# A change to a kernel

A Trainium2 kernel in Tile. Each change is traced through the code before it is run; then its result is given, and at the end why.

## The inputs

From the reference program:

~~~python
D_MODEL = 1024
BATCH = 1
SEQ = 256
DEPTH = 2
N_A = DEPTH // 2
N_B = DEPTH - N_A
MEM_LEN = 256
MEM_HEADS = 4
MEM_DH = D_MODEL // (2 * MEM_HEADS)
MEM_WIDTH = MEM_HEADS * MEM_DH
GLA_HEADS = 4
GLA_DV = D_MODEL // (2 * GLA_HEADS)
GLA_DK = GLA_DV // 2
GLA_QK = GLA_HEADS * GLA_DK
GLA_V = GLA_HEADS * GLA_DV
GLA_RANK = 16
GLA_TAU = 16.0
GLA_CHUNK = 64
NSA_HEADS = 8
NSA_GROUPS = 2
NSA_HPG = NSA_HEADS // NSA_GROUPS
NSA_DH = D_MODEL // (2 * NSA_HEADS)
NSA_WIDTH = NSA_HEADS * NSA_DH
KV_WIDTH = NSA_GROUPS * NSA_DH
CMP_BLOCK = 32
CMP_STRIDE = 16
CMP_HIDDEN = 256
SEL_BLOCK = 64
SEL_TOPN = 16
WINDOW = 512
Q_BLOCK = 128
FFN_DIM = ((8 * D_MODEL // 3 + 127) // 128) * 128
CONV_WIDTH = 3
EPS = 1e-6
A_PROJ = 2 * GLA_QK + 2 * GLA_V + GLA_RANK + MEM_WIDTH
B_PROJ = NSA_WIDTH + 3 * NSA_HEADS + MEM_WIDTH
SHARED_KV_PROJ = 6 * KV_WIDTH
F32 = jnp.float32
DEPTH_2 = 1
CHUNK = 64
N_META = 16
D_MIX = D_MODEL
D_ATTN = D_MIX // 2
HEAD_DIM = 64
D_POOL = D_MIX - D_ATTN
def setup_inputs(seed=0):
    out = dict(first_inputs(seed))
    for name, value in second_inputs(seed + 1).items():
        if name != "x":
            out[name + "_2"] = value
    return out
def setup_inputs(seed=0):
    import zlib
    import numpy as np
    out = dict(_drawn_inputs(seed))
    spreads = {}
    factors = {'g_mem': 8.0,
     'conv_b': 7.468,
     'a_b_alpha': 8.0,
     'a_g_head': 5.127,
     'g_kv': 8.0,
     'pe_k': 8.0,
     'pe_v': 2.681,
     'q_norm_w_2': 6.156,
     'k_norm_w_2': 8.0}
    for name, (base, spread) in spreads.items():
        noise = np.random.default_rng([zlib.crc32(name.encode()), seed]).standard_normal(out[name].shape)
        drawn = base * np.exp(spread * noise) if base else spread * noise
        out[name] = __import__('jax').numpy.asarray(drawn.astype(out[name].dtype))
    for name, factor in factors.items():
        out[name] = (out[name] * factor).astype(out[name].dtype)
    return out
~~~

## The kernel

This version passes the check below. Parts that the changes do not touch are left out, as marked.

~~~python
import numpy as np
import concourse.bass as bass
import concourse.tile as tile
from concourse import mybir
FT = mybir.dt.float32
FR = mybir.dt.float32r
I32 = mybir.dt.int32
U8 = mybir.dt.uint8
AF = mybir.ActivationFunctionType
OP = mybir.AluOpType
AX = mybir.AxisListType
PSUM = bass.MemoryType.PSUM
D, T, KD, META, LT, FF, NF = 1024, 256, 8, 16, 272, 2816, 22
# ... lines 14 to 23 stand in the diff
    return _blk(name, l, [(c0, 128)])
def _half(name, l, c0):
    return [_blk(name, l, [(c0, 512)])]
def _down(name, l, m):
# ... lines 28 to 31 left out
FGC = _blk("w_in_2", 0, [(1536, 8), (-1, 24)])
def _bq(j):
    return _blk("b_w_in", 0, [(64 * j, 64), (64 * (4 + j), 64)])
VSW = _blk("w_kv", None, [(3 * 128, 128), (5 * 128, 128)])
def _consts():
    c = {}
# ... lines 38 to 44 stand in the diff
        j, t = i[:, None], i[None, :]
        same = j // (2 * s) == t // (2 * s)
        second = (t % (2 * s)) >= s
        mid = (t // (2 * s)) * 2 * s + s
        lv.append((same & np.where(second, (j >= mid) & (j <= t), (j > t) & (j < mid))).astype(np.float32))
        mk.append((same & (j < mid)).astype(np.float32)[:, np.flatnonzero(second[0])])
    mk.append(np.eye(128, dtype=np.float32))
    c["mlev"] = np.concatenate(lv, 1)
    c["mpre"] = (i[:, None] <= i[None, :]).astype(np.float32)
    c["gmask"] = np.concatenate(mk, 1)
    t, s = i[:, None] + 128, np.arange(256)[None, :]
    c["dist"] = np.where(t >= s, t - s, 3.0e38).astype(np.float32)
    bc = []
    for tt in range(2):
        t = i[:, None, None, None] + 128 * tt
        j, g, n = np.arange(4)[None, :, None, None], np.arange(2)[None, None, :, None], np.arange(16)[None, None, None, :]
        d = t - (16 * n + 31)
        slope = 2.0 ** -(4.0 * g + j + 1.0)
        bc.append(np.where((d >= 0) & (n < 15), -slope * d, NEG).astype(np.float32).reshape(128, 128))
    c["distc"] = np.concatenate(bc, 1)
    c["hmask"] = (i[:, None] // 16 == np.arange(8)[None, :]).astype(np.float32)
    r = np.zeros((128, 128), np.float32)
# ... lines 67 to 70 left out
    c["four"] = (i[:, None] % 32 == np.arange(32)[None, :]).astype(np.float32)
    r = np.zeros((128, 128), np.float32)
    r[:16] = np.tile(np.eye(16, dtype=np.float32), (1, 8))
# ... lines 74 to 79 left out
for _k, _v in CONST.items():
    COFF[_k] = (_o, _v.shape[1])
    _o += _v.shape[1]
NCONST = _o
VOFF, _o = {}, 0
for _k, _n in (("g_mix0", 8), ("g_mix1", 8), ("g_ffn0", 8), ("g_ffn1", 8), ("g_mem0", 8), ("g_mem1", 8), ("g_kv", 8),
               ("g_final", 8), ("norm1", 8), ("norm2", 8), ("conv_w0", 66), ("conv_w1", 66), ("conv_b0", 22),
               ("conv_b1", 22), ("g_head", 1), ("qn", 1), ("kn", 1), ("pool_scale", 4), ("b_fg", 1), ("pe_k", 16),
# ... lines 88 to 91 left out
class Ev:
    def __init__(self):
        self.t = None
class Slots:
    def __init__(self, tiles):
        self.free = [(0.0, i, t) for i, t in enumerate(tiles)]
# ... lines 98 to 104 stand in the diff
LNEXP, EXPTANH, SILU = "natural_log_exp_and_others", "exp_and_others", "silu_and_others"
TABLES = {"Exp": (LNEXP, EXPTANH), "Ln": (LNEXP,), "Silu": (SILU,), "Tanh": (EXPTANH,)}
LOAD, TICK = 1.3, 3.4
HOP = {"P": 0.2, "V": 0.13, "S": 0.17, "G": 0.17, "D": 0.1}
class Sched:
    def __init__(self, nc):
        self.nc, self.exp_set = nc, LNEXP
        self.at = dict.fromkeys("PVSGD", 0.0)
        self.threads, self.now, self.hop, self.n, self.table, self.busy = [], 0.0, 0.0, 0, None, {}
    def spawn(self, gen, prio=5):
        th = Thread(gen, prio, self.now + self.hop, self.n)
        self.n += 1
        self.threads.append(th)
        self.threads.sort(key=lambda x: (x.prio, x.n))
        self._advance(th, None)
        return th.done
    def set(self, ev):
        ev.t = self.now + self.hop
    def give(self, slots, tile):
        slots.free.append((self.now + self.hop, self.n, tile))
        self.n += 1
    def _advance(self, th, value):
        keep = self.now, self.hop
# ... lines 128 to 135 stand in the diff
            self.threads.remove(th)
        self.now, self.hop = keep
    def _settle(self):
        moved = True
        while moved:
            moved = False
            for th in list(self.threads):
                it = th.item
                if it is None or isinstance(it, Op):
                    continue
                if isinstance(it, Slots):
                    if it.free:
                        best = min(it.free, key=lambda f: f[:2])
                        it.free.remove(best)
                        if best[0] > th.t:
                            th.t, th.eng = best[0], None
                        self._advance(th, best[2])
                        moved = True
                    continue
                evs = [it] if isinstance(it, Ev) else it
                if all(e.t is not None for e in evs):
                    last = max([e.t for e in evs], default=0.0)
                    if last > th.t:
                        th.t, th.eng = last, None
                    self._advance(th, None)
                    moved = True
    def tables(self, name):
# ... lines 163 to 168 stand in the diff
            dur *= 2
        left = dur
        while left > 0:
            n = min(left, (tick + 1) * TICK - start)
            self.busy[tick] = self.busy.get(tick, 0.0) + n * share
            left, start, tick = left - n, start + n, tick + 1
        return dur
    def run(self):
        while True:
            self._settle()
            best = None
            for th in self.threads:
# ... lines 181 to 200 stand in the diff
            self._advance(th, None)
def _n(ap):
    n = 1
    for s in ap.shape[1:]:
        n *= s
    return n
class Eng:
    def __init__(self, name, eng):
        self.name, self.eng = name, eng
    def __getattr__(self, op):
        f = getattr(self.eng, op)
        def make(out, *a, **k):
            n = _n(out)
            table = None
            if self.name == "S":
                if op == "activation":
                    func = str(a[1]).split(".")[-1]
                    table = func if func in TABLES else None
# ... lines 219 to 221 left out
            elif self.name == "V":
# ... lines 223 to 225 left out
                if op == "reciprocal":
# ... lines 227 to 232 left out
            return Op(self.name, d, lambda: f(out, *a, **k), table=table)
# ... lines 234 to 236 left out
        self.ev, self.uses, self.hi, self.lo = Ev(), 0, None, None
def _plan():
    s = _std
# ... lines 240 to 256 left out
def _chunks(plan):
    out, n, size = [], 0, 0
    for i, b in enumerate(plan):
# ... lines 260 to 280 left out
        self.sch, self.plan, self.dram, self.dma, self.V, self.S = sch, plan, dram, dma, V, S
# ... lines 282 to 333 left out
        self.ev = [Ev() for _ in range(n)]
def body(tc, io):
    from contextlib import ExitStack
    nc = tc.nc
    sch = Sched(nc)
    V, S, G = Eng("V", nc.vector), Eng("S", nc.scalar), Eng("G", nc.gpsimd)
    P = nc.tensor
    spawn, give = sch.spawn, sch.give
# ... lines 342 to 344 left out
    def slots(pl, n, shape, name, dt=FT):
        return Slots([pl.tile(shape, dt, name=f"{name}{i}") for i in range(n)])
    def dma(dst, src, q=None):
        n = _n(dst) * 4.0 * dst.shape[0]
        return Op("D", 0.05 + n / 370e3, lambda: (q or nc.sync).dma_start(dst, src), lat=2.0)
# ... lines 350 to 354 left out
    def pe(*calls, side=1):
        def fn():
            for o, a, b, s, e in calls:
                r = P.matmul(o, a, b, start=s, stop=e)
            return r
        cost = [mmcost(a, b) for _, a, b, _, _ in calls]
        op = Op("P", sum(cost) / side, fn)
        op.share = sum(c * a.shape[0] * _n(a) for c, (_, a, _, _, _) in zip(cost, calls)) / 16384.0 / op.dur
        op.n = len(calls)
        return op
    def tr(*calls):
        def fn():
            for o, a, b in calls:
                r = P.transpose(o, a, b)
            return r
        op = Op("P", 0.11 * len(calls), fn)
        op.share = calls[0][1].shape[0] * _n(calls[0][1]) / 16384.0
        op.n = len(calls)
        return op
    base = pool("base")
    W = Weights(sch, _plan(), io["w"], dma, V, S, slots(base, 2, [128, CHUNK], "wraw"),
                slots(base, NP, [128, PIECE], "whi", FR), slots(base, NP, [128, PIECE], "wlo", FR))
    sets = Slots([(base.tile([128, KD, LT], FR, name=f"xh{i}"), base.tile([128, KD, LT], FR, name=f"xl{i}"))
                  for i in range(2)])
    heads = (base.tile([128, KD, T], FR, name="ch"), base.tile([128, KD, T], FR, name="cl"))
    x = base.tile([128, KD, T], FT, name="x")
    mem = base.tile([128, KD, T], FT, name="mem")
    meta = base.tile([128, KD, META], FT, name="meta")
    vec = base.tile([128, NVEC], FT, name="vec")
    cst = base.tile([128, NCONST], FT, name="cst")
    sqs = slots(base, 3, [128, LT], "sqt")
    sums = slots(base, 3, [128, T], "sum")
    norms = Slots([(base.tile([128, 2], FT, name=f"nt{i}"), base.tile([128, T], FT, name=f"nb{i}")) for i in range(3)])
    tiny = slots(base, 12, [128, 32], "tiny")
# ... lines 389 to 394 stand in the diff
    def v3(t, a, n=None):
        n = n or 512 // a
        return t[:, :a * n].rearrange("p (a b) -> p a b", a=a)
    def C(name):
        o, n = COFF[name]
        return cst[:, o:o + n]
    def vcol(name, i=0):
        o, n = VOFF[name]
        return vec[:, o + i:o + i + 1]
    def vcols(name):
# ... lines 405 to 414 stand in the diff
            for i, (p, o, m) in enumerate(W.get(b)):
                kk = b[3] + i
                yield p.ev, st.ev[kk]
                wh, wl = p.hi[:, o:o + m], p.lo[:, o:o + m]
                xh, xl = cols(st.hi[:, kk, :]), cols(st.lo[:, kk, :])
                yield pe((ps, wh, xh, k == 0, False), (ps, wh, xl, False, False), (ps, wl, xh, False, k == n - 1))
                W.used(p)
                k += 1
    def mm3_tok(pss, blocks, st):
        n, k = sum(b[4] - b[3] for b in blocks), 0
        for b in blocks:
            for i, (p, o, m) in enumerate(W.get(b)):
# ... lines 427 to 436 left out
    def evac(ev, bank, *ops):
        def th():
            for o in ops:
                yield o
            give(acc, bank)
            sch.set(ev)
        spawn(th(), 2)
    def proj(b, st, nm, out, ev, scale=None, n=T, rb=None):
        bank = yield acc
        ps = bank[:sum(c for _, c in b[2]), :n]
        yield from mm3(ps, [b], st)
        p = out.shape[0]
        def th():
            yield nm.ev
            r = (nm.rb if rb is None else rb)[:p, :]
            if scale is None:
                yield V.tensor_mul(out, ps[:p, :], r)
            else:
                yield V.scalar_tensor_tensor(out, ps[:p, :], scale, r, op0=OP.mult, op1=OP.mult)
            give(acc, bank)
            sch.set(ev)
        spawn(th(), 2)
    def proj_tok(blocks, st, nm, outs, ev):
        bk = []
        for _ in range(2):
            b = yield acc
            bk.append(b)
        n = outs[0].shape[1]
        yield from mm3_tok([b[:, :n] for b in bk], blocks, st)
        def th():
            yield nm.ev
            for tt in range(2):
                yield S.activation(outs[tt], bk[tt][:, :n], AF.Copy, scale=nm.rt[:, tt:tt + 1])
                give(acc, bk[tt])
            sch.set(ev)
        spawn(th(), 2)
    def split(src, hi, lo):
        yield S.copy(hi, src)
        yield V.tensor_sub(lo, src, hi.bitcast(FT))
    def scaled_split(src, g, hi, lo):
        yield S.activation(hi, src, AF.Copy, scale=g)
        yield V.scalar_tensor_tensor(lo, src, g, hi.bitcast(FT), op0=OP.mult, op1=OP.subtract)
    def set_tile(src, g, st, m, after=(), cuts=((0, T, 0),)):
# ... lines 480 to 486 left out
        yield V.tensor_scalar(y.bitcast(I32), v.bitcast(I32), 1, None, op0=OP.logical_shift_right)
# ... lines 488 to 492 left out
    class Sum:
        def __init__(self, sq, n=T):
            self.sq, self.n, self.ev = sq, n, [Ev() for _ in range(KD)]
        def add(self, src, m, after=(), **kw):
# ... lines 497 to 509 left out
        bank = yield att
# ... lines 511 to 515 left out
        for tt in range(2):
            yield V.tensor_scalar(dg[:, tt, :], ident, rt[:, tt:tt + 1], None, op0=OP.mult)
        bank = yield att
        yield pe((bank[:, :256], ones, dg, True, True))
        give(diag, dg)
        for tt in range(2):
# ... lines 522 to 540 left out
    def residual(m, bank, sm, outs, after=()):
# ... lines 542 to 567 left out
    def mem_attend(mq, mq_ev, kT, k_ev, v, v_ev, st, ps_, pts):
# ... lines 569 to 587 left out
        def head(h):
            pT = yield pts
            evs = [Ev(), Ev()]
# ... lines 591 to 603 left out
    def ffn(l, fs, nm, ready, after, second=False):
        with tc.tile_pool(name=f"ffn{l}", bufs=1, reuse_waits="tile") as pl:
# ... lines 606 to 662 left out
    def load(ev, dst, src, prio=1):
# ... lines 664 to 671 left out
    def main():
# ... lines 673 to 681 left out
        sm = Sum(sq)
# ... lines 683 to 688 left out
        sch.exp_set = "natural_log_exp_and_others"
        with tc.tile_pool(name="gla", bufs=1, reuse_waits="tile") as pl:
            def t_(shape, name, dt=FT):
                return pl.tile(shape, dt, name=name)
# ... lines 693 to 746 left out
            at, ax = t_([128, 2, 2, 2, 128], "gat"), t_([128, 2, 2, 128], "gax")
# ... lines 748 to 828 left out
            def out_rows(tt):
# ... lines 830 to 836 left out
                for h in range(4):
                    calls.append((po[:, h, :], at[:, tt, h % 2, h // 2, :], v[:, tt, h * 128:h * 128 + 128], True, tt == 0))
                    if tt == 1:
                        calls.append((po[:, h, :], ax[:, h % 2, h // 2, :], v[:, 0, h * 128:h * 128 + 128], False, True))
                yield pe(*calls)
                on = (lt, la)[tt].rearrange("p a (b c) -> p (a b) c", c=128)
                for h in range(4):
                    yield S.activation(on[:, h, :], po[:, h, :], AF.Square, accum_out=ms[:, h:h + 1])
                yield V.tensor_scalar(ms[:, 0:4], ms[:, 0:4], 1.0 / 128.0, EPS, op0=OP.mult, op1=OP.add)
                yield from rsqrt(ms[:, 0:4], ro, ms[:, 8:12])
                yield V.tensor_mul(on, po, ro[:, :, None].to_broadcast([128, 4, 128]))
                give(att, bank)
                give(tiny, ms)
                bank = yield att
                pt = v3(bank, 4)
                yield tr(*[(pt[:, h, :], on[:, h, :], ident) for h in range(4)])
                yield silu_ev
                yield V.scalar_tensor_tensor(on, pt, vcol("g_head"), sr[:, :, c], op0=OP.mult, op1=OP.mult)
# ... lines 855 to 870 left out
            mq, mq_ev = t_([128, 4, T], "mq"), [Ev() for _ in range(4)]
            for h in range(4):
                yield from proj(_std("a_w_in", 0, 1552 + 128 * h), xs, nm, mq[:, h, :], mq_ev[h], mqscale)
# ... lines 874 to 877 left out
            e0, e1 = (yield e_), (yield e_)
            mkT, mv = e0.rearrange("p (a b) -> p a b", a=4), e1.rearrange("p (a b) -> p a b", a=2)
            mk_ev, mv_ev = [Ev() for _ in range(4)], Ev()
            mem_attend(mq, mq_ev, mkT, mk_ev, mv, mv_ev, heads_a, slots(pl, 3, [128, T], "mp"), slots(pl, 2, [128, 2, T], "mpT"))
# ... lines 882 to 889 left out
            yield [nm.ev]
        give(norms, nm.pair)
        fs, sq, nm = Set((yield sets)), (yield sums), Norm((yield norms))
        sm = Sum(sq)
# ... lines 894 to 902 stand in the diff
            b["sm"] = Sum(b["sq"])
        def after0(m, bank):
            residual(m, bank, ((b["sm"], {}),), ((b["ks"], vcol("g_kv", m), WHOLE), (b["qs"], vcol("g_mix1", m), WHOLE)))
# ... lines 906 to 914 stand in the diff
            def t_(shape, name, dt=FT):
                return pl.tile(shape, dt, name=name)
            ck2, ck2_ev = {n: t_([128, 2, 64], f"c{n}2") for n in "kv"}, Ev()
            cks = slots(pl, 2, [128, 4, 256], "ck1")
# ... lines 919 to 924 left out
            sv4, mkT = t_([128, 4, T], "sv4"), t_([128, 4, T], "mkT")
            mv = sv4.rearrange("p a b -> p (a b)").rearrange("p (a b) -> p a b", a=2)
            for i, n in enumerate("kv"):
                s0, s1, e0 = sv4[:, 2 * i, :], sv4[:, 2 * i + 1, :], Ev()
                src[n] = (s0, s1)
                yield from proj(_std("w_kv", None, 128 * i), ks, nm, s0, e0)
# ... lines 931 to 936 left out
            kbd, vbd, hT = t_([128, 32], "kbd"), t_([128, 8, 64], "vbd"), t_([128, 4, 32], "hT")
            vc, pcT = t_([32, 64], "vc"), t_([128, T], "pcT")
            cmp_ev, pc_ev, gate_ev, gates = Ev(), Ev(), Ev(), t_([128, 2, 24], "gates")
            q, q_ev = t_([128, 4, T], "nq"), [Ev() for _ in range(4)]
# ... lines 941 to 946 left out
            def ck_load(n, a, t):
                yield dma(t, io[f"w_c{n}1"][:, 4 * a:4 * a + 4, :])
                ck_box[n, a].append(t)
                sch.set(ck_box[n, a][0])
            spawn(ck_loads(), 3)
            def compress():
                flat, hq = t_([128, 16, 32], "flat"), t_([128, 2, 256], "hq")
                yield G.memset(flat, 0.0)
                for i, n in enumerate("kv"):
                    yield src_ev[n]
                    o = VOFF[f"pe_{n}"][0]
                    for half in range(2):
                        r = slice(half * 64, half * 64 + 64)
                        for g in range(2):
                            sv = src[n][0 if g == half else 1].rearrange("q (n r b) -> q r b n", r=8, b=2)
                            for jh in range(2):
                                yield V.tensor_add(flat[r, jh * 8:jh * 8 + 8, g * 16:g * 16 + 15], sv[r, :, half, jh:jh + 15],
                                                   vec[r, o + jh * 8:o + jh * 8 + 8, None].to_broadcast([64, 8, 15]))
                    sch.set(flat_ev[i])
                    pq = yield att
                    for a in range(4):
                        yield ck_box[n, a][0]
                        ck1 = ck_box[n, a][1]
                        yield pe(*[(pq[32 * b:32 * b + 32, :256], flat[:, 4 * b + a, :], ck1[:, b, :], a == 0, a == 3) for b in range(4)], side=4)
                        give(cks, ck1)
                    yield S.copy(hq[:, i, :], pq[:, :256])
# ... lines 973 to 1005 left out
                for tt in range(2):
                    bank = yield att
                    yield pe(*[(bank[:, j * 32:j * 32 + 32], q[:, j, tt * 128:tt * 128 + 128], kbd, True, True) for j in range(4)])
                    sc, mx = t_([128, 8, 16], f"csc{tt}"), t_([128, 8], f"cmx{tt}")
# ... lines 1010 to 1052 left out
            biases, p_, pTs = slots(pl, 4, [128, T], "nbias"), slots(pl, 4, [128, 2, T], "np"), [slots(pl, 6, [128, 2 * n, 128], f"npT{n}") for n in (1, 2)]
            pv_ev = [Ev() for _ in range(4)]
            def chain(j, g, tt, bias, pT, out):
# ... lines 1056 to 1062 left out
                mx, sm_ = t[:, 0:2], t[:, 2:4]
# ... lines 1064 to 1081 left out
                yield S.copy(pT[:, 0:2 * nk, :], pt)
                give(att, bank)
                sch.set(out)
            def heads_of(j):
# ... lines 1086 to 1088 left out
                bs, got, evs = [], {}, []
                for g in range(2):
                    b = yield biases
                    bs.append(b)
                    yield G.tensor_scalar(b, C("dist"), -2.0 ** -(4 * g + j + 1), None, op0=OP.mult)
                for tt in range(2):
                    for g in range(2):
                        got[g, tt] = yield pTs[tt]
                        evs.append(Ev())
                        spawn(chain(j, g, tt, bs[g], got[g, tt], evs[-1]), 3)
                yield evs
                for b in bs:
                    give(biases, b)
# ... lines 1102 to 1104 left out
                for tt in range(2):
                    nk, c = tt + 1, slice(tt * 128, tt * 128 + 128)
                    calls = [(po[g * 64:g * 64 + 64, c], vbd[:, 2 * j + g, :], pcT[:, c], True, False) for g in range(2)]
                    for b in range(2):
                        for k in range(nk):
                            for g in range(2):
                                calls.append((po[g * 64:g * 64 + 64, c], vsw[:, k, b * 128 + g * 64:b * 128 + g * 64 + 64],
                                              got[g, tt][:, b * nk + k, :], False, b == 1 and k == nk - 1))
                    yield pe(*calls, side=2)
# ... lines 1114 to 1121 left out
            mq, mq_ev = t_([128, 4, T], "mq"), [Ev() for _ in range(4)]
            for h in range(4):
                yield from proj(_std("b_w_in", 0, 536 + 128 * h), qs, nm, mq[:, h, :], mq_ev[h], mqscale)
# ... lines 1125 to 1129 left out
            mem_attend(mq, mq_ev, mkT, mk_ev, mv, mv_ev, heads_b, slots(pl, 2, [128, T], "mp"), slots(pl, 2, [128, 2, T], "mpT"))
# ... lines 1131 to 1137 left out
        give(norms, nm.pair)
        give(norms, nm_mem.pair)
        fs, sq, nm = Set((yield sets)), (yield sums), Norm((yield norms))
        sm = Sum(sq)
# ... lines 1142 to 1150 stand in the diff
            c["s4"], c["shh"] = Sum(c["sq4"]), Sum(c["sqh"])
            spawn(meta_rows(c["hs"]), 4)
        def meta_rows(hs):
            msq = yield tiny
            t = yield tiny
            for j in range(KD):
                yield S.activation(t[:, :META] if j else msq[:, :META], meta[:, j, :], AF.Square)
                if j:
                    yield V.tensor_add(msq[:, :META], msq[:, :META], t[:, :META])
                yield from scaled_split(meta[:, j, :], vcol("norm1", j), hs.hi[:, j, 128:144], hs.lo[:, j, 128:144])
            bank = yield att
            yield pe((bank[0:16, 0:1], msq[:, :META], ones[:, 0:1], True, True))
            yield V.tensor_scalar(t[0:16, 0:1], bank[0:16, 0:1], 1.0 / D, EPS, op0=OP.mult, op1=OP.add)
            yield from rsqrt(t[0:16, 0:1], t[0:16, 1:2], t[0:16, 2:3])
            yield V.tensor_scalar(msq[0:16, 0:16], ident[0:16, 0:16], t[0:16, 1:2], None, op0=OP.mult)
            yield pe((bank[:, 16:32], ones[0:16, :], msq[0:16, 0:16], True, True))
            yield S.copy(rb2[:, 128:144], bank[:, 16:32])
            give(att, bank)
            give(tiny, msq)
            give(tiny, t)
            sch.set(rm_ev)
        def after1(m, bank):
            residual(m, bank, ((c["s4"], {}), (c["shh"], {"scale": vcol("g_final", m)})),
# ... lines 1174 to 1183 stand in the diff
        def both_norms():
            yield s4.ev[KD - 1]
            a, b = (yield tiny), (yield tiny)
            yield from mean_tok(sq4, a[:, 0:2])
            give(sums, sq4)
            yield from rsqrt(a[:, 0:2], nm4.rt, a[:, 2:4])
            yield shh.ev[KD - 1]
            bank = yield att
            yield pe(*[(bank[:, tt:tt + 1], sqh[:, tt * 128:tt * 128 + 128], ones[:, 0:1], True, True) for tt in range(2)])
            give(sums, sqh)
            yield V.tensor_mul(b[:, 0:2], bank[:, 0:2], nm4.rt)
            give(att, bank)
            yield V.tensor_mul(b[:, 0:2], b[:, 0:2], nm4.rt)
            yield V.tensor_scalar(b[:, 0:2], b[:, 0:2], 1.0 / D, EPS, op0=OP.mult, op1=OP.add)
            yield from rsqrt(b[:, 0:2], a[:, 0:2], a[:, 2:4])
# ... lines 1199 to 1204 stand in the diff
            spawn(hidden(), 6)
        def hidden():
            yield from bcast_tok(nm4.rt, (nm4.rb[:, 0:128], nm4.rb[:, 128:256]))
            yield hs.ev
            for m in range(KD):
                yield V.scalar_tensor_tensor(x[:, m, :], x[:, m, :], vcol("g_final", m), nm4.rb, op0=OP.mult, op1=OP.mult)
# ... lines 1211 to 1219 stand in the diff
            def t_(shape, name, dt=FT):
                return pl.tile(shape, dt, name=name)
# ... lines 1222 to 1255 stand in the diff
                yield V.memset(one8, 1.0)
                yield f_ev
                yield S.activation(f1, f1, AF.Identity, bias=vec[0:8, VOFF["b_fg"][0]:VOFF["b_fg"][0] + 1])
                yield S.activation(f2, f1, AF.Abs)
                yield S.activation(f2, f2, AF.Exp, scale=-1.0)
                yield S.activation(f2, f2, AF.Ln, bias=1.0)
                yield V.scalar_tensor_tensor(f1, f1, 0.0, f2, op0=OP.min, op1=OP.subtract)
                init = 0.0
                for a, b in ((128, 144), (0, 128), (144, 272)):
                    yield V.tensor_tensor_scan(cum[:, a:b], one8[:, a:b], f1[:, a:b], init, OP.mult, OP.add)
# ... lines 1266 to 1268 left out
                yield tr((pt[:, 0, :], cum[:, 0:128], ident[0:8, 0:8]), (pt[:, 1, :], cum[:, 144:272], ident[0:8, 0:8]))
                yield S.copy(cumt, pt)
# ... lines 1271 to 1273 left out
            biases = Slots([(pl.tile([128, 144], FT, name=f"fbias0_{i}"), pl.tile([128, LT], FT, name=f"fbias1_{i}")) for i in range(3)])
            p_ = slots(pl, 4, [128, LT], "fp")
            pms, pmT, pm_ev = [t_([128, 8, 16], f"pm{tt}") for tt in range(2)], t_([128, T], "pmT"), Ev()
            pT = {(h, tt): t_([128, tt + 1, 128], f"fpT{h}_{tt}") for h in range(8) for tt in range(2)}
            qn_ev, kn_ev = [Ev() for _ in range(4)], [Ev() for _ in range(4)]
            p_ev = {(h, tt): Ev() for h in range(8) for tt in range(2)}
            def head(h):
# ... lines 1281 to 1308 stand in the diff
                yield S.activation(p[:, 0:n], p[:, 0:n], AF.Exp, bias=mx, accum_out=sm_)
                yield V.reciprocal(sm_, sm_)
                yield V.tensor_scalar(p[:, 0:n], p[:, 0:n], sm_, None, op0=OP.mult)
                give(tiny, t)
                bank = yield att
                pt = v3(bank, tt + 1, 128)
                yield tr(*[(pt[:, i, :], p[:, a:a + 128], ident) for i, a in enumerate((0, 144)[:tt + 1])])
                yield G.tensor_copy(pms[tt][:, h, :], p[:, 128:144])
                give(p_, p)
                yield V.tensor_copy(pT[h, tt], pt)
                give(att, bank)
                sch.set(p_ev[h, tt])
# ... lines 1321 to 1340 stand in the diff
                yield list(p_ev.values())
                bank = yield att
                yield tr(*[(bank[:, tt * 128:tt * 128 + 128], pms[tt].rearrange("p a b -> p (a b)"), ident) for tt in range(2)])
                yield S.copy(pmT, bank[:, 0:256])
# ... lines 1345 to 1347 left out
            us, ss = slots(pl, 2, [128, LT], "pu"), slots(pl, 2, [128, LT], "pss")
            pooled = slots(pl, 2, [128, T], "pooled")
            def pooling(g, bank):
                yield nm2.ev
                u = yield us
                for (a, b), o in (((128, 144), 0), ((0, 128), 16), ((144, 272), 144)):
                    yield V.tensor_mul(u[:, o:o + b - a], bank[:, a:b], rb2[:, a:b])
                give(acc, bank)
                s = u
                for i in range(g + 1):
                    d, o = 1 << i, (1 << (i + 1)) - 1
                    s2 = yield ss
                    yield G.tensor_add(s2[:, o:], s[:, o:], s[:, o - d:LT - d])
                    if s is not u:
# ... lines 1362 to 1364 left out
                yield V.scalar_tensor_tensor(pd, s[:, 16:], 1.0 / (2 << g), u[:, 16:], op0=OP.mult, op1=OP.subtract)
# ... lines 1366 to 1371 left out
                yield from scaled_split(bank[:, :T], vcol("pool_scale", g), heads_c.hi[:, 4 + g, :], heads_c.lo[:, 4 + g, :])
                give(att, bank)
                sch.set(heads_c.ev[4 + g])
            for g in range(4):
                bank = yield acc
                yield from mm3(bank[:, :LT], [_std("w_in_2", 0, 1544 + 128 * g)], hs)
                spawn(pooling(g, bank), 3)
            v, vm, vmb = t_([128, 2, 512], "fv"), t_([16, 512], "fvm"), t_([128, 8, 64], "vmb")
            vts, v_ev, vm_ev = slots(pl, 2, [128, LT], "vt"), [Ev() for _ in range(4)], Ev()
            def values(j, vt, ev):
# ... lines 1382 to 1384 left out
                yield tr(*[(pv[0:b - a, i, :], vt[:, a:b], ident) for i, (a, b) in enumerate(((0, 128), (144, 272), (128, 144)))])
                give(vts, vt)
                yield S.copy(v[:, :, j * 128:j * 128 + 128], pv[:, 0:2, :])
                yield S.copy(vm[:, j * 128:j * 128 + 128], pv[0:16, 2, :])
                give(att, bank)
                sch.set(v_ev[j])
            def meta_values():
                yield v_ev
                bank = yield att
                yield pe((bank, C("repm")[0:16, :], vm, True, True))
                yield V.tensor_mul(vmb, v3(bank, 8), C("hmask")[:, :, None].to_broadcast([128, 8, 64]))
                give(att, bank)
                sch.set(vm_ev)
            for j in range(4):
                e1 = Ev()
                vt = yield vts
                yield from proj(_std("w_in_2", 0, 1024 + 128 * j), hs, nm2, vt, e1, n=LT)
                spawn(values(j, vt, e1), 3)
            spawn(meta_values(), 3)
            give(sets, hs.pair)
            def mix(j):
# ... lines 1406 to 1410 left out
                for tt in range(2):
                    c = slice(tt * 128, tt * 128 + 128)
                    for i in range(tt + 2):
                        for e in range(2):
                            h = 2 * j + e
                            o = po[e * 64:e * 64 + 64, c]
                            if i <= tt:
                                calls.append((o, v[:, i, h * 64:h * 64 + 64], pT[h, tt][:, i, :], i == 0, False))
                            else:
                                calls.append((o, vmb[:, h, :], pmT[:, c], False, True))
                yield pe(*calls, side=2)
# ... lines 1422 to 1427 left out
            def first(m, bank):
                part[m] = residual(m, bank, (), (), (h_ev,))
            yield from out_half("w_out_2", 4, heads_c, first)
            yield heads_c.ev
        fs, sq, nm = Set((yield sets)), (yield sums), Norm((yield norms))
        sm = Sum(sq)
# ... lines 1434 to 1442 stand in the diff
                yield V.tensor_add(y[:, :T], bank[:, :T], x[:, m, :])
                give(acc, bank)
                yield dma(io["out"][m], y[:, :T], )
                give(sqs, y)
            spawn(th(), 1)
        yield from ffn(2, fs, nm, tuple, last, second=True)
    with tc.manual_schedule():
        sch.tables(LNEXP)
        spawn(main(), 9)
# ... lines 1452 to 1458 stand in the diff
def _layout(inputs, plan):
    a = {k: np.asarray(v) for k, v in inputs.items()}
    def src(b):
        w = a[b[0]]
        return w if b[1] is None else w[b[1]]
    bo = a["b_w_out"]
    a["b_w_out"] = np.concatenate([bo[:, 0:512].reshape(-1, 2, 4, 64, D).transpose(0, 2, 1, 3, 4).reshape(-1, 512, D),
                                   bo[:, 512:]], 1)
    w = np.zeros(NW, np.float32)
# ... lines 1468 to 1480 left out
    vec = np.zeros((128, NVEC), np.float32)
    def put(name, v):
        o, n = VOFF[name]
        vec[:v.shape[0], o:o + n] = v
# ... lines 1485 to 1495 left out
    put("qn", np.concatenate([a["q_norm_w_2"][0]] * 2)[:, None])
    put("kn", np.concatenate([a["k_norm_w_2"][0]] * 2)[:, None])
# ... lines 1498 to 1501 left out
    wal = np.zeros((64, 256), np.float32)
    wal[0:16] = a["a_w_alpha"][0]
    wal[32] = a["a_b_alpha"][0]
    sel = np.zeros((8, 8, 128), np.float32)
    for h in range(8):
        sel[h, h] = -1.0
    def feat(v):
        return np.ascontiguousarray(v.T.reshape(KD, 128, -1).transpose(1, 0, 2))
    def ktiles(v):
        return np.ascontiguousarray(v.reshape(-1, 128, v.shape[1]).transpose(1, 0, 2))
    def quarters(v):
        return np.ascontiguousarray(v.reshape(4, 4, 128, 256).transpose(2, 1, 0, 3).reshape(128, 16, 256))
    return {
        "w": w, "x": feat(a["x"][0]), "mem": feat(a["mem"][0]), "meta": feat(a["meta_tokens_2"]), "vec": vec,
        "cst": np.concatenate(list(CONST.values()), 1), "gcst": np.concatenate(list(GCONST.values()), 1), "gmask": GMASK,
        "sel": sel.reshape(8, 1024), "w_alpha": wal,
        "w_ck1": quarters(a["w_ck1"]), "w_cv1": quarters(a["w_cv1"]), "w_ck2": ktiles(a["w_ck2"]),
        "w_cv2": ktiles(a["w_cv2"]), "w_pool": np.ascontiguousarray(a["w_pool_2"][0].transpose(1, 0, 2)),
# ... lines 1520 to 1522 left out
          "w_cv1": (128, 16, 256), "w_ck2": (128, 2, 64), "w_cv2": (128, 2, 64), "w_pool": (128, 4, 128)}
def build():
    import concourse.bacc as bacc
# ... lines 1526 to 1532 stand in the diff
    from concourse.bass_utils import run_bass_kernel_spmd
    nc, plan = build()
    arrays = _layout(inputs, plan)
    r = run_bass_kernel_spmd(nc, [{f"in_{n}_dram": v for n, v in arrays.items()}], core_ids=[0])
    out = r.results[0]["out_0_dram"]
    return np.ascontiguousarray(out.reshape(D, T).T).reshape(1, T, D)
~~~

## The check

Each version is built for the chip and then run in the instruction-level simulator with its race detector on. The run must end, and the outputs must be finite and agree with the reference within bounds. A version can fail by a data race, a semaphore race, a deadlock, NaN or inf, wrong values, a read of memory that it has not written, or a refusal by the build. The simulator fills memory that was never written with NaN and refuses most reads of bytes that still belong to an earlier tile. Tile gives a tile its slot at its first write; tiles of one tag take their slots in the order in which the code first writes them, while other ready work may be reordered; a deadlock over slots is found when the kernel is built. The race detector takes semaphore waits and drains, with what follows from them, as order. Queue order serves between TensorE's matmuls and transposes, except in the row-tile case below; on another engine it does not order a compute instruction's write after an earlier compute instruction's read, whatever the distance. It also counts as data races, when nothing orders them, two engines on one PSUM bank and 32-partition quadrant, reads included; two matmuls from different row tiles of one tiling mode into one bank and quadrant; and two Pool instructions in which different Q7 cores both read or both write the same 16 partitions, the cores being counted from each operand's start partition. A wait on an engine's compute instruction covers its earlier compute instructions. Most reads of SBUF or PSUM bytes last written under another tensor's name are refused, padding included.

## Change 1, to the kernel above

~~~diff
--- before.py
+++ after.py
@@ -14,10 +14,7 @@
 EPS = 1e-6
 NEG = -3.0e38
 CHUNK, PIECE, NW = 2048, 1024, 37322752
-DEBUG = False
 NP = 4
-TC = {}
-LOG = None
 def _blk(name, l, cols, k0=0, k1=8):
     return (name, l, tuple(cols), k0, k1)
 def _std(name, l, c0):
@@ -38,7 +35,7 @@
     i = np.arange(128)
     c["ident"] = np.eye(128, dtype=np.float32)
     c["ones"] = np.ones((128, 128), np.float32)
-    c["blk"] = (i[:, None] // 64 == i[None, :] // 64).astype(np.float32)
+    c["half"] = (i[:, None] // 64 == np.arange(2)[None, :]).astype(np.float32)
     c["msuf"] = (i[:, None] > i[None, :]).astype(np.float32)
     lv, mk = [], []
     for s in (64, 32, 16, 8, 4, 2, 1):
@@ -98,7 +95,10 @@
         self.n = len(tiles)
 class Op:
     def __init__(self, eng, dur, fn, lat=0.0, table=None):
-        self.eng, self.dur, self.fn, self.lat, self.table = eng, dur, fn, lat, table
+        self.eng, self.dur, self.fn, self.lat, self.table, self.alt = eng, dur, fn, lat, table, None
+    def __or__(self, other):
+        self.alt = other
+        return self
 class Thread:
     def __init__(self, gen, prio, t, n):
         self.gen, self.prio, self.t, self.n, self.item, self.eng, self.done = gen, prio, t, n, None, None, Ev()
@@ -128,8 +128,6 @@
         self.now, self.hop = th.t, HOP.get(th.eng, 0.0)
         try:
             th.item = th.gen.send(value)
-            if LOG is not None and isinstance(th.item, Slots): th.why = "slot " + str(th.item.free[0][2] if th.item.free else th.item.n)[:40]
-            elif LOG is not None and not isinstance(th.item, Op): th.why = "ev"
         except StopIteration:
             th.item = None
             th.done.t = th.t
@@ -163,6 +161,10 @@
         self.table = name
         self.nc.scalar.preload_act_table_set(name)
         self.at["S"] += LOAD
+    def cost(self, th, op):
+        hop = 0.0 if th.eng is None or op.eng == th.eng in "PD" else HOP[th.eng]
+        load = LOAD if op.table and self.table not in TABLES[op.table] else 0.0
+        return max(self.at[op.eng], th.t + hop) + load
     def array(self, start, dur, share):
         tick = int(start / TICK)
         if self.busy.get(tick - 1, 0.0) < 0.37 * TICK:
@@ -181,20 +183,19 @@
                 it = th.item
                 if not isinstance(it, Op):
                     continue
-                hop = 0.0 if th.eng is None or it.eng == th.eng in "PD" else HOP[th.eng]
-                start = max(self.at[it.eng], th.t + hop)
-                cost = start + (LOAD if it.table and self.table not in TABLES[it.table] else 0.0)
+                cost = self.cost(th, it)
+                if it.alt is not None and self.cost(th, it.alt) + it.alt.dur < cost + it.dur:
+                    it = it.alt
+                    cost = self.cost(th, it)
                 if best is None or cost < best[0] - 1e-9:
-                    best = (cost, start, th)
+                    best = (cost, it, th)
             if best is None:
                 assert not self.threads, [(t.prio, t.gen.__name__, type(t.item)) for t in self.threads]
                 return max(self.at.values())
-            cost, start, th = best
-            it = th.item
+            cost, it, th = best
             if it.table and self.table not in TABLES[it.table]:
                 self.tables(self.exp_set if it.table == "Exp" else TABLES[it.table][0])
-            if LOG is not None: old = self.at[it.eng]; r = it.fn(); LOG.append((it.eng, old, cost, it.dur, th.gen.__name__, getattr(th, "why", ""), th.gen.gi_frame.f_lineno, th.gen.gi_yieldfrom.gi_frame.f_lineno if th.gen.gi_yieldfrom is not None else 0, th.prio, getattr(it, 'n', 1), getattr(getattr(r, 'ins', r), 'name', None), id(th)))
-            else: it.fn()
+            it.fn()
             dur = it.dur if it.eng != "P" else self.array(cost, it.dur, it.share)
             self.at[it.eng] = cost + dur
             th.t, th.eng = cost + dur + it.lat, it.eng
@@ -389,6 +390,7 @@
     diag = slots(base, 1, [128, 2, 128], "dg")
     rb2 = base.tile([128, LT], FT, name="rb2")
     gfn = base.tile([128, KD], FT, name="gfn")
+    rco, rsq = base.tile([128, 10], FT, name="rco"), base.tile([128, 10], FT, name="rsq")
     banks = pool("banks", space=PSUM)
     acc = slots(banks, 4, [128, 512], "acc")
     att = slots(banks, 4, [128, 512], "att")
@@ -405,10 +407,6 @@
         o, n = VOFF[name]
         return vec[:, o:o + n]
     ident, ones = C("ident"), C("ones")
-    def dbg(name, ap):
-        if DEBUG:
-            d = nc.dram_tensor("dbg_" + name, tuple(ap.shape), FT, kind="ExternalOutput").ap()
-            nc.gpsimd.dma_start(d, ap)
     def mm3(ps, blocks, st, cols=lambda a: a):
         n, k = sum(b[4] - b[3] for b in blocks), 0
         for b in blocks:
@@ -894,9 +892,6 @@
         yield from out_half("a_w_out", 4, heads_a, lambda m, bank: residual(
             m, bank, ((sm, {}),), ((fs, vcol("g_ffn0", m), WHOLE),), (part[m],)))
         norm_rows(nm, sm, sq)
-        if DEBUG:
-            yield sm.ev
-            dbg("x_mix0", x)
         b = {}
         def ready0():
             b["ks"], b["qs"], b["nm"], b["sq"] = Set((yield sets)), Set((yield sets)), Norm((yield norms)), (yield sums)
@@ -906,9 +901,6 @@
         yield from ffn(0, fs, nm, ready0, after0)
         ks, qs, nm = b["ks"], b["qs"], b["nm"]
         norm_rows(nm, b["sm"], b["sq"])
-        if DEBUG:
-            yield b["sm"].ev
-            dbg("x_ffn0", x)
         sch.exp_set = "exp_and_others"
         heads_b = Set(heads)
         with tc.tile_pool(name="nsa", bufs=1, reuse_waits="tile") as pl:
@@ -1142,9 +1134,6 @@
         yield from out_half("b_w_out", 4, heads_b, lambda m, bank: residual(
             m, bank, ((sm, {}),), ((fs, vcol("g_ffn1", m), WHOLE),), (part[m],)))
         norm_rows(nm, sm, sq)
-        if DEBUG:
-            yield sm.ev
-            dbg("x_mix1", x)
         rm_ev, c = Ev(), {}
         def ready1():
             c["hs"], c["sq4"], c["sqh"] = Set((yield sets), w=LT), (yield sums), (yield sums)
@@ -1174,10 +1163,6 @@
                      ((c["hs"], gfn[:, m:m + 1], ((0, 128, 0), (128, 128, 144))),))
         yield from ffn(1, fs, nm, ready1, after1)
         hs, sq4, sqh, s4, shh = c["hs"], c["sq4"], c["sqh"], c["s4"], c["shh"]
-        if DEBUG:
-            yield s4.ev
-            yield shh.ev
-            dbg("x_ffn1", x)
         nm2, nm4 = Norm(), Norm((yield norms))
         nm2.rb = rb2
         h_ev = Ev()
@@ -1199,6 +1184,18 @@
             yield V.tensor_mul(a[:, 0:2], a[:, 0:2], nm4.rt)
             yield rm_ev
             yield from bcast_tok(a[:, 0:2], (rb2[:, 0:128], rb2[:, 144:272]))
+            bank = yield att
+            yield pe((bank[:, 0:1], rb2[0:1, 16:144], ones[0:1, 0:1], True, True))
+            yield V.tensor_copy(a[:, 4:5], a[:, 1:2])
+            yield V.tensor_copy(a[:, 1:2], a[:, 0:1])
+            yield V.tensor_copy(a[:, 2:4], bank[:, 0:1].to_broadcast([128, 2]))
+            yield V.tensor_copy(a[:, 5:6], a[:, 4:5])
+            give(att, bank)
+            yield V.tensor_copy(rco[:, 0:6], a[:, 0:6])
+            yield V.tensor_copy(rco[:, 6:8], a[:, 0:2])
+            yield V.tensor_copy(rco[:, 8:10], a[:, 4:6])
+            yield V.scalar_tensor_tensor(rsq, rco, 1.0 / 64.0, rco, op0=OP.mult, op1=OP.mult)
+            yield V.tensor_scalar(rco[:, 6:10], rco[:, 6:10], -0.5, None, op0=OP.mult)
             sch.set(nm2.ev)
             give(tiny, a)
             give(tiny, b)
@@ -1211,9 +1208,6 @@
             give(norms, nm4.pair)
             sch.set(h_ev)
         spawn(both_norms(), 1)
-        if DEBUG:
-            yield h_ev
-            dbg("h", x)
         sch.exp_set = "natural_log_exp_and_others"
         heads_c = Set(heads)
         with tc.tile_pool(name="fox", bufs=1, reuse_waits="tile") as pl:
@@ -1222,34 +1216,52 @@
             sel, wpool, sel_ev, wp_ev = t_([8, 1024], "sel"), t_([128, 4, 128], "wpool"), Ev(), Ev()
             load(sel_ev, sel, io["sel"], 5)
             load(wp_ev, wpool, io["w_pool"], 5)
-            coef, coef_ev = t_([128, 2], "coef"), Ev()
+            coef, coef_ev = t_([128, 1], "coef"), Ev()
             q, k = t_([128, 4, T], "fq"), t_([128, 4, LT], "fk")
-            hn = [slots(pl, 2, [128, LT], f"hn_{n}") for n in "myz"]
+            hns, hnd = slots(pl, 2, [128, LT + T], "hns"), slots(pl, 2, [128, 24], "hnd")
+            rq, rqi = t_([128, 4, 2, 2], "rq"), t_([128, 4, 2, 2], "rqi")
             def coefs():
-                yield V.tensor_scalar(coef[:, 0:1], vcol("qn"), -0.0625, None, op0=OP.mult)
-                yield V.tensor_scalar(coef[:, 1:2], vcol("kn"), -0.5, None, op0=OP.mult)
+                yield V.scalar_tensor_tensor(coef, vcol("qn"), -0.0625, vcol("kn"), op0=OP.mult, op1=OP.mult)
                 sch.set(coef_ev)
             spawn(coefs(), 4)
-            def head_norm(buf, n, cf, ev, out):
-                yield ev, coef_ev
-                s = yield sqs
-                yield S.activation(s[:, :n], buf, AF.Square)
-                bank = yield att
-                yield pe((bank[:, :n], C("blk"), s[:, :n], True, True))
-                give(sqs, s)
-                mt, yt, zt = (yield hn[0]), (yield hn[1]), (yield hn[2])
-                mn, y, z = mt[:, :n], yt[:, :n], zt[:, :n]
-                yield V.tensor_scalar(mn, bank[:, :n], 1.0 / 64.0, EPS, op0=OP.mult, op1=OP.add)
-                give(att, bank)
-                yield S.activation(y, mn, AF.Ln)
+            def squares(bank, n, s, out, scale, ev):
+                if scale is None:
+                    yield S.copy(out, bank[:, :n]) | V.tensor_copy(out, bank[:, :n])
+                else:
+                    yield coef_ev
+                    yield S.activation(out, bank[:, :n], AF.Copy, scale=scale)
+                yield S.activation(s, bank[:, :n], AF.Square)
+                give(acc, bank)
+                sch.set(ev)
+            def head_norm(j, s, evs, q_out, k_out):
+                yield evs
+                d = yield hnd
+                v, y, z = d[:, 0:10], d[:, 10:20], d[:, 20:24]
+                bank = yield att
+                half = C("half")
+                yield pe(*[(bank[:, 2 * i:2 * i + 2], s[:, a:a + 128], half, True, True) for i, a in enumerate((0, 16, 144, LT, LT + 128))])
+                give(hns, s)
+                yield nm2.ev
+                yield V.tensor_mul(v, bank[:, 0:10], rsq)
+                give(att, bank)
+                yield V.tensor_scalar(v, v, EPS, None, op0=OP.add)
+                yield S.activation(y, v, AF.Ln)
                 yield S.activation(y, y, AF.Exp, scale=-0.5)
-                yield V.tensor_mul(z, y, y)
-                yield V.tensor_mul(z, z, mn)
-                yield V.scalar_tensor_tensor(z, z, 3.0, y, op0=OP.subtract, op1=OP.mult)
-                yield V.scalar_tensor_tensor(buf, buf, cf, z, op0=OP.mult, op1=OP.mult)
-                for sl, t in zip(hn, (mt, yt, zt)):
-                    give(sl, t)
-                sch.set(out)
+                yield V.tensor_mul(v, v, y)
+                yield V.tensor_mul(v, v, y)
+                yield V.scalar_tensor_tensor(y, v, 3.0, y, op0=OP.subtract, op1=OP.mult)
+                yield V.tensor_mul(y, y, rco)
+                rqj = rq[:, j].rearrange("p a b -> p (a b)")
+                bank = yield att
+                yield pe(*[(bank[e * 64:e * 64 + 64, o:o + n], y[:, 2 * i + e:2 * i + e + 1].to_broadcast([128, 64]), ident[:, a:a + n], True, True)
+                           for i, (o, a, n) in enumerate(((0, 0, 128), (128, 112, 16), (144, 0, 128))) for e in range(2)], side=2)
+                yield V.tensor_copy(rqj, y[:, 6:10])
+                yield V.reciprocal(rqi[:, j].rearrange("p a b -> p (a b)"), rqj)
+                give(hnd, d)
+                sch.set(q_out)
+                yield V.tensor_mul(k[:, j, :], bank[:, :LT], k[:, j, :])
+                give(att, bank)
+                sch.set(k_out)
             f1, f2, cum, one8 = t_([8, LT], "f1"), t_([8, LT], "f2"), t_([8, LT], "cum"), t_([8, LT], "one8")
             cumt, f_ev, cum_ev = t_([128, 2, 8], "cumt"), Ev(), Ev()
             def forget():
@@ -1281,28 +1293,31 @@
                 j = h // 2
                 yield cum_ev, sel_ev
                 yield qn_ev[j], kn_ev[j]
-                both = yield biases
+                both, t = (yield biases), (yield tiny)
                 bank = yield att
                 yield pe((bank[:, :LT], sel[:, h * 128:h * 128 + 128], cum, True, True))
                 ends = []
                 for tt in range(2):
                     n = 144 if tt == 0 else LT
                     b = both[tt]
-                    yield S.activation(b[:, 0:n], bank[:, 0:n], AF.Identity, bias=cumt[:, tt, h:h + 1])
+                    ri = rqi[:, j, tt, h % 2:h % 2 + 1]
+                    yield V.tensor_mul(t[:, tt:tt + 1], cumt[:, tt, h:h + 1], ri)
+                    yield S.activation(b[:, 0:n], bank[:, 0:n], AF.Identity, scale=ri, bias=t[:, tt:tt + 1])
                     ends.append(Ev())
                     spawn(chain(h, tt, n, b, ends[tt]), 3)
                 give(att, bank)
+                give(tiny, t)
                 yield ends
                 give(biases, both)
             def chain(h, tt, n, b, end):
                 j, r, d0 = h // 2, slice((h % 2) * 64, (h % 2) * 64 + 64), 144 * tt
                 yield G.affine_select(b[:, d0:d0 + 128], b[:, d0:d0 + 128], pattern=[[-1, 128]], compare_op=OP.is_ge,
-                                      fill=NEG, base=0, channel_multiplier=1)
+                                      fill=-1.0e30, base=0, channel_multiplier=1)
                 p, t = (yield p_), (yield tiny)
                 bank = yield att
                 yield pe((bank[:, :n], q[r, j, tt * 128:tt * 128 + 128], k[r, j, 0:n], True, True))
                 mx, sm_ = t[:, 0:1], t[:, 1:2]
-                yield V.tensor_tensor_reduce(p[:, 0:n], bank[:, :n], b[:, 0:n], 1.0, -3.4e38, OP.add, OP.max, mx)
+                yield V.tensor_tensor_reduce(p[:, 0:n], bank[:, :n], b[:, 0:n], rq[:, j, tt, h % 2:h % 2 + 1], -3.4e38, OP.add, OP.max, mx)
                 give(att, bank)
                 sch.set(end)
                 yield V.tensor_scalar(mx, mx, -1.0, None, op0=OP.mult)
@@ -1321,20 +1336,15 @@
             order = _second_order()
             yield from proj(order[0], hs, nm2, f1, f_ev, n=LT)
             for j in range(4):
-                e1, e2 = Ev(), Ev()
-                yield from proj(_std("w_in_2", 0, 512 + 128 * j), hs, nm2, k[:, j, :], e1, n=LT)
-                spawn(head_norm(k[:, j, :], LT, coef[:, 1:2], e1, kn_ev[j]), 3)
+                evs = [Ev(), Ev()]
+                sj = yield hns
+                bank = yield acc
+                yield from mm3(bank[:, :LT], [_std("w_in_2", 0, 512 + 128 * j)], hs)
+                spawn(squares(bank, LT, sj[:, :LT], k[:, j, :], coef, evs[0]), 2)
                 bank = yield acc
                 yield from mm3(v3(bank, 2, 128), [_std("w_in_2", 0, 128 * j)], hs, strided)
-                def qev(j=j, bank=bank, e2=e2):
-                    yield nm2.ev
-                    for tt in range(2):
-                        yield V.tensor_mul(q[:, j, tt * 128:tt * 128 + 128], bank[:, tt * 128:tt * 128 + 128],
-                                           rb2[:, 144 * tt:144 * tt + 128])
-                    give(acc, bank)
-                    sch.set(e2)
-                spawn(qev(), 2)
-                spawn(head_norm(q[:, j, :], T, coef[:, 0:1], e2, qn_ev[j]), 3)
+                spawn(squares(bank, T, sj[:, LT:], q[:, j, :], None, evs[1]), 2)
+                spawn(head_norm(j, sj, evs, qn_ev[j], kn_ev[j]), 3)
                 for h in (2 * j, 2 * j + 1):
                     spawn(head(h), 3)
             def meta_probs():
@@ -1434,9 +1444,6 @@
         yield from out_half("w_out_2", 0, heads_c, lambda m, bank: residual(
             m, bank, ((sm, {}),), ((fs, vcol("norm2", m), WHOLE),), (part[m],)))
         norm_rows(nm, sm, sq)
-        if DEBUG:
-            yield sm.ev
-            dbg("h_mix", x)
         def last(m, bank):
             def th():
                 y = yield sqs
@@ -1452,7 +1459,6 @@
         end = sch.run()
     assert not W.blocks
     ctx.close()
-    print("scheduled", end)
     return W.plan, end
 def strided(a):
     return bass.AP(tensor=a.tensor, offset=a.offset, ap=[list(a.ap[0]), [144, 2], [1, 128]])
@@ -1526,7 +1532,7 @@
     nc = bacc.Bacc("TRN2", target_bir_lowering=False, num_devices=1)
     io = {n: nc.dram_tensor(f"in_{n}_dram", s, FT, kind="ExternalInput").ap() for n, s in SHAPES.items()}
     io["out"] = nc.dram_tensor("out_0_dram", (KD, 128, T), FT, kind="ExternalOutput").ap()
-    with tile.TileContext(nc, **TC) as tc:
+    with tile.TileContext(nc) as tc:
         plan, _ = body(tc, io)
     return nc, plan
 def kernel(**inputs):
~~~

### Trace

1. Hunks in order.
- `DEBUG`, `TC`, `LOG`, `dbg` and the print go. Constant `blk` [128,128] becomes `half` [128,2].
- `Op` gains `alt` and `__or__`. `Sched.cost` is factored out, and `run` may pick the alternative.
- Base tiles `rco` and `rsq` [128,10] are added.
- `both_norms` gains one `att` bank, one matmul and several Vector ops on `a`, `rco`, `rsq`, all before `sch.set(nm2.ev)`.
- In `fox`, `coef` is one column. Pools `hns` [128,528]x2 and `hnd` [128,24]x2 replace `hn`, and `rq`, `rqi` are added.
- `squares` and a new `head_norm` appear. `head` takes a `tiny` and scales the bias. `chain` uses fill -1e30 and scale `rq`. The j loop is rewritten.

2. Debug removal. Each `yield sm.ev` or `yield h_ev` sat under `if DEBUG`, with DEBUG False, so no live wait is lost. Printed uses of the removed names are all removed. `TileContext(nc, **TC)` had an empty dict.

3. `C("blk")`: its only printed use was the old `head_norm`. How `_consts` is divided into CONST and GCONST is in left-out lines, so this rests unseen. `half[i,c]` is 1 when i//64 == c, with shape 2 by the `np.arange(2)[None, :]` axis.

4. Scheduler. `yield S.copy(..) | V.tensor_copy(..)` parses as yielding the `|` result, an Op with `alt`. In `run`, `it` is replaced locally and travels in `best`, so exactly one `fn` is called and `it.eng` is that engine. The table load is now inside `cost`, and the later comparison for loading is unchanged. The decision happens at build time, so the emitted program is fixed.

5. `both_norms`. After `bcast_tok`, rb2[:,0:128] and [:,144:272] are written, and rb2[:,128:144] is written by `meta_rows` before `rm_ev`, which is awaited. The matmul has lhsT rb2[0:1,16:144] (K=1, M=128), rhs ones[0:1,0:1] and output bank[:,0:1]. Partition p gets rb2[0,16+p]: p=0 token 16, p=111 token 127, p=112..127 meta 0..15. All bytes are written.

6. The copies. Start: a0=r0, a1=r1. Then a4=r1, a1=r0, a2:4=rm, a5=r1, giving [r0,r0,rm,rm,r1,r1]. Is r1 overwritten before it is saved? No: `a[:, 4:5]` is copied first, and Tile orders the same-engine dependencies. rco = those six, then r0,r0,r1,r1; rsq = rco²/64 over ten columns. Only afterwards are columns 6:10 multiplied by -0.5, so rsq is not affected.

7. `squares`, j=0. k: bank[:, :272] is copied to k[:,0,:] scaled by coef = -0.0625·qn·kn, and its raw square goes to sj[:, :272]. q: bank[:, :256] goes raw to q[:,0,:], with its square in sj[:,272:528]. `v3(bank,2,128)` covers exactly those 256 columns. The squares come from the bank, not from scaled k, so the norm excludes kn as before.

8. PSUM sharing: if V copies q, S then squares the same bank. Could these two reads collide? No data dependence separates them, but both are accesses to one Tile tensor, and Tile puts order between two engines in one bank, reads included. The Trainium skill's PSUM page makes read against read an error, so this is the access that relies on that tracking. For k both readers are Scalar. `give(acc, bank)` follows both reads.

9. `head_norm` first matmuls: slices at a=0, 16, 144, 272, 400, each 128 wide, ending at 528. Outputs are columns 0:2 to 8:10. Group 1 is columns 16..143, meta on partitions 112..127, matching rco[:,2:4]. Each has start True on disjoint columns with nothing accumulating, so cleared bits do no harm. K=128 throughout, so there is one row tile.

10. Arithmetic. v = sum·r²/64 + EPS, y = v^-0.5, v becomes v·y·y, y becomes (v-3)y = -2y'. Times rco: k columns -2y'r; q columns (-2)(-0.5)y'r = y'r, positive. k becomes raw·(-0.0625·qn·kn)·(-2y'r) = 0.125·qn·kn·y'·r·raw, the same product as the old -0.0625·(-2) on q times -0.5·(-2) on k. The sign and factor agree.

11. Broadcast matmuls: lhsT is y's column 2i+e repeated 64 times, rhs is ident[:,a:a+n]. i=0: output 0:128 takes tokens 0..127. i=1: output 128:144 with ident 112:128 takes the meta rows. i=2: 144:272. Output partitions are e·64..e·64+63, the head's own half. These are column tiles over all 128 rows, not differing row tiles. The stationary step of 0 lies within the partition; the Trainium skill names no rule against it, and its FWL step range includes 0, though fp32 does not use it. `tensor_mul(k, bank, k)` has one PSUM input.

12. `rq[:,j,tt,e]` takes y columns 6+2tt+e, with partition = query token. `rqi` is its reciprocal, of a positive finite value. `give(hnd, d)` comes after the reads of y are issued.

13. `head`: t = cumt·ri, b = bank·ri + t = (cumt - cum)/rq. `chain` then needs rq·(q·k + b) = normalised logit + forget bias, provided `tensor_tensor_reduce` multiplies the op0 result by its fourth value, which 1.0 hid before, and takes a [128,1] operand there. A pointer scalar is a normal Vector operand by the Trainium skill's VectorE page; the builder's signature is not printed. Overflow: fill -1e30 times rq stays finite for rq below 3e8, and EPS bounds y' at 1000. With -3e38, rq above 1.13 would overflow, and this fill avoids it.

14. Deadlock over slots. Before `nm2.ev`, two `head_norm` threads may hold both `hnd` and two of four `att` banks. `both_norms` takes `att` one at a time, so two banks remain. `hns` is released before the `nm2.ev` wait; for j=2 and j=3 the slots come free, and j=3's `head_norm` waiting on `hnd` does not stop `both_norms`. `acc` may be filled by `pooling` waiting on `nm2.ev`, yet `both_norms` uses no `acc`. `tiny`: at most 3 heads (limited by `biases`) plus 4 chains (limited by `p_`) is 7 of 12, plus two held elsewhere.

15. Events. `qn_ev[j]` and `kn_ev[j]` are each set once; q is written before `evs`, k before `k_out`. `coef_ev` is set by `coefs`, independent of the rest. In `head`, `give(tiny, t)` follows both activations reading t.

16. Space: `hn` was 6528 bytes per partition; `hns` is 4224, `hnd` 192, and `rq` and `rqi` are 64 each. The constants shrink by 504 and the base tiles add 80. This is a net decrease.

17. Weighing. The algebra, column maps, slots and events all close. The riskiest new access is V and S both reading the q bank in `squares`, closed by Tile's same-bank ordering of two engines. What stays open is the pointer scale in `tensor_tensor_reduce` and the unseen constant split, either of which would be a build refusal. The forecast is a pass.

Verdict before the run: it passes the check (chance of passing: 80 in 100).

### Result

The version passed the check.

## Why change 1 passed

A near version read memory that it had not written, or went out of bounds:

~~~text
RuntimeError: Attempt to read data for sbuf tensor tiny4_95 (id: 43) accessed memory that's uninitialized
~~~

From that version to this one:

~~~diff
--- before.py
+++ after.py
@@ -196,5 +196,5 @@
             if it.table and self.table not in TABLES[it.table]:
                 self.tables(self.exp_set if it.table == "Exp" else TABLES[it.table][0])
-            else: it.fn()
+            it.fn()
             dur = it.dur if it.eng != "P" else self.array(cost, it.dur, it.share)
             self.at[it.eng] = cost + dur
~~~

The easiest place to break was the cleanup of `run`. The old code had an `if LOG is not None: ...` line followed by `else: it.fn()`. Deleting only the first half leaves syntactically valid Python in which the `else` belongs to `if it.table and self.table not in TABLES[it.table]:`. An operation that needs a table load would then get its load, its cost and its thread advance, but its instruction would never be issued.

The plain `it.fn()` in this version issues the chosen operation whether or not a load came first.

The near version differs only in that `else`, and its run stopped on a read of `tiny4_95`, "memory that's uninitialized". The message does not name the pair. A likely one is a skipped softmax `AF.Exp` with `accum_out`, whose sum lies in a `tiny` tile, and the following `V.reciprocal`. The dropped call comes from the code; the refusal of unwritten bytes is the check's rule.

The new head normalisation holds too: raw squares times `rsq` give the scaled mean square, `rqi` divides the bias, and the `rq` scale in `chain` restores it.

On a chip. No chip run of this version is shown, and a pass in the simulator leaves that open.

The trace in hindsight. Step 4 closes the place where the near version broke: "exactly one `fn` is called and `it.eng` is that engine". It does not test the binding of the old `else`, and step 17 ranks the shared q bank as riskiest instead.

One false step. Step 17 says of its two open points "either of which would be a build refusal"; a scale that the builder accepts but applies differently from step 13's reading would build and give wrong values.

Recounted and right: 528 columns, 6528, 4224, 192, 64, 504 and 80 bytes, factor 0.125.

Step 3 rested on the unseen constant split, step 13 on an unprinted signature. The pass settles for the simulator that the build accepts the pointer scale and that values agree within bounds, and that `half` is reachable through `C`.

To carry over. When logging is stripped from a scheduler that emits instructions, check which `if` a surviving `else` now belongs to, and that every path that charges an operation's cost also calls its emitting function exactly once.
